# A change to a kernel

A Trainium2 kernel in Tile. Each change is traced through the code before it is run; then its result is given, and at the end why.

## The inputs

From the reference program:

~~~python
D_MODEL = 1024
BATCH = 1
SEQ = 512
DEPTH = 2
N_MIXERS = 2
D_FF = ((8 * D_MODEL // 3 + 127) // 128) * 128
HALF_STEP = 0.5
RMS_EPS = 1e-6
MASK_VALUE = -1e30
NSA_HEAD_DIM = 64
NSA_HEADS = D_MODEL // NSA_HEAD_DIM
NSA_KV_HEADS = NSA_HEADS // 4
NSA_GROUP = NSA_HEADS // NSA_KV_HEADS
CMP_BLOCK = 32
CMP_STRIDE = 16
CMP_HIDDEN = NSA_HEAD_DIM
SEL_BLOCK = 64
N_SELECT = 16
WINDOW = 512
Q_BLOCK = 32
FORCED_SCORE = 1e4
NSA_IN = NSA_HEADS * NSA_HEAD_DIM + 6 * NSA_KV_HEADS * NSA_HEAD_DIM + 3 * NSA_HEADS
RWKV_HEAD_DIM = 64
RWKV_HEADS = D_MODEL // RWKV_HEAD_DIM
DECAY_LORA = max(32, int(round(1.8 * D_MODEL ** 0.5 / 32)) * 32)
AAA_LORA = max(32, int(round(1.8 * D_MODEL ** 0.5 / 32)) * 32)
GATE_LORA = max(32, int(round(0.6 * D_MODEL ** 0.8 / 32)) * 32)
GN_EPS = 64e-5
RWKV_IN = 3 * D_MODEL + DECAY_LORA + AAA_LORA + GATE_LORA
kernel_name = 'hybrid_nsa_rwkv7_macaron_sandwich'
_first_inputs = setup_inputs
_narrow_inputs = setup_inputs
~~~

The reference program's inputs, by name, type and shape:

~~~text
x: float32 [1, 512, 1024]
ffn1_norm_pre: float32 [2, 1024]
ffn1_w_gu: float32 [2, 1024, 5632]
ffn1_w_down: float32 [2, 2816, 1024]
ffn1_norm_post: float32 [2, 1024]
mix_norm_pre: float32 [2, 1024]
nsa_w_in: float32 [1, 1024, 2608]
nsa_pe_k: float32 [1, 32, 64]
nsa_w_ck1: float32 [1, 32, 64, 64]
nsa_w_ck2: float32 [1, 64, 64]
nsa_pe_v: float32 [1, 32, 64]
nsa_w_cv1: float32 [1, 32, 64, 64]
nsa_w_cv2: float32 [1, 64, 64]
nsa_w_out: float32 [1, 1024, 1024]
rwkv_mu: float32 [1, 6, 1024]
rwkv_w_in: float32 [1, 1024, 3360]
rwkv_w0: float32 [1, 1024]
rwkv_w_w2: float32 [1, 64, 1024]
rwkv_a0: float32 [1, 1024]
rwkv_w_a2: float32 [1, 64, 1024]
rwkv_w_g2: float32 [1, 160, 1024]
rwkv_k_k: float32 [1, 1024]
rwkv_k_a: float32 [1, 1024]
rwkv_r_k: float32 [1, 16, 64]
rwkv_gn_w: float32 [1, 1024]
rwkv_gn_b: float32 [1, 1024]
rwkv_w_out: float32 [1, 1024, 1024]
mix_norm_post: float32 [2, 1024]
ffn2_norm_pre: float32 [2, 1024]
ffn2_w_gu: float32 [2, 1024, 5632]
ffn2_w_down: float32 [2, 2816, 1024]
ffn2_norm_post: float32 [2, 1024]
~~~

## The kernel

This version passes the check below. Parts that the changes do not touch are left out, as marked.

~~~python
import math
from itertools import chain
from contextlib import ExitStack
import numpy as np
import concourse.bass as bass
import concourse.tile as tile
from concourse import mybir
from concourse.masks import make_identity
F32 = mybir.dt.float32
F32R = mybir.dt.float32r
AF = mybir.ActivationFunctionType
OP = mybir.AluOpType
AX = mybir.AxisListType
PSUM = bass.MemoryType.PSUM
P = 128
S = 512
D = 1024
KT = D // P
FF = 2816
FT = FF // P
NB = S // P
CH = 1024
TAIL = 3
NRAW = 3
NW = 4
# ... lines 26 to 29 left out
C = 64
GN_EPS = 64e-5
# ... lines 32 to 40 left out
NSP = 9
NSQ = 5
NPT = 6
def weave(first, *others, every=1):
    for i, _ in enumerate(first):
        for g in others:
            if i % every == 0:
                next(g, None)
class Fill:
    def __init__(self, *gs):
        self.all = (i for g in gs for i in g)
# ... lines 52 to 56 left out
class Net:
    def __init__(self, ctx, tc, io):
        self.tc, self.nc, self.io = tc, tc.nc, io
        nc = self.nc
        self.const = ctx.enter_context(tc.tile_pool(name="const", bufs=1))
        self.act = ctx.enter_context(tc.tile_pool(name="act", bufs=1))
        self.ps = ctx.enter_context(tc.tile_pool(name="ps", bufs=4, space=PSUM))
        dram = ctx.enter_context(tc.tile_pool(name="park", bufs=1, space=bass.MemoryType.DRAM))
        self.hpark = dram.tile([S, D], F32, name="hpark")
        self.dram = dram
        self.ident = self.const.tile([P, P], F32, name="ident")
        self.mhalf = self.const.tile([P, 16], F32, name="mhalf")
        nc.vector.memset(self.mhalf, -0.5)
        self.wpool = ctx.enter_context(tc.tile_pool(name="wpool", bufs=1))
        self.chunk = 0
        self.stack = []
        self.turn = {}
        self.kinds = KINDS
        self.pins = {}
        self.first = []
    def cst(self, name):
        c0, n, rows = CONST[name]
# ... lines 79 to 83 left out
    def pop(self, n=1):
        for _ in range(n):
            self.stack.pop().__exit__(None, None, None)
# ... lines 87 to 104 left out
        self.slots = self.push("slots")
    def bank(self, kind="bank"):
        k = self.kinds[kind]
        i = self.turn.get(kind, 0)
        self.turn[kind] = i + 1
        tag = f"p{k[i % len(k)]}"
        return self.ps.tile([P, 512], F32, tag=tag, name=tag, bufs=1)
    def slot(self, dtype=F32, shape=(P, S)):
        return self.slots.tile(list(shape), dtype, tag="slot", name="slot", bufs=self.nslots)
    def small(self, shape, name, bufs=4, dtype=F32):
        return self.work.tile(list(shape), dtype, tag=name, name=name, bufs=bufs)
# ... lines 116 to 133 stand in the diff
            (eng or nc.vector).tensor_sub(lo, raw, hi.bitcast(F32))
        return raw, hi, lo
    def ahead(self, c0):
        c, self.chunk = self.chunk, c0
        for _ in range(4):
            raw = self.raw_weights()
            hi, lo = [[self.slot(F32R) for _ in range(2)] for _ in range(2)]
            for i in range(2):
                self.split(raw[:, S * i:S * i + S], hi[i], lo[i])
            self.first.append((raw, hi, lo))
        self.chunk = c
    def gain(self, name, i, tag):
        g = self.hpool.tile([P, D], F32, tag=tag, name=tag)
        self.nc.sync.dma_start(out=g, in_=self.io[name][i:i + 1, :].to_broadcast([P, D]))
# ... lines 148 to 155 stand in the diff
    def xn(self):
        return self.work.tile([P, D], F32, name="xn", bufs=4)
    def early_pair(self):
        t = self.xn().bitcast(F32R)
        return t[:, 0:S], t[:, S:2 * S]
    def junk(self):
        return self.small([P, 512], "junk", 1)
    def rstd(self, src, half=1.0):
        nc = self.nc
        ss = self.small([P, 2], "ss")
        for q in range(2):
            nc.scalar.activation(self.junk(), src[q], AF.Square, scale=1.0 / (half * math.sqrt(D)),
                                 accum_out=ss[:, q:q + 1])
        r = self.small([P, 2], "rstd")
        nc.vector.tensor_scalar(r[:, 0:1], ss[:, 0:1], ss[:, 1:2], 1e-6 / half ** 2, op0=OP.add, op1=OP.add)
        nc.gpsimd.tensor_tensor(r[:, 1:2], r[:, 0:1], self.mhalf[:, 0:1], op=OP.pow)
        return r[:, 1:2]
    def prenorm(self, b, g, alone=False):
        nc = self.nc
        lo, hi = [slice(q * 512, q * 512 + 512) for q in range(2)]
# ... lines 176 to 184 left out
    def by_feat(self, x, q, kind):
        t = self.bank(kind)
        for j in range(4):
            kt = q * 4 + j
            self.nc.tensor.transpose(t[:, j * P:(j + 1) * P], x[:, kt * P:(kt + 1) * P], self.ident)
        return t.rearrange("p (k c) -> p k c", k=4)
    def to_feat(self, b, x, xh, xl, kind=None):
        for q in range(2):
            tv = self.by_feat(x, q, kind or ("bank", "bank", "sc", "pt")[b])
            ks, tb = slice(q * 4, q * 4 + 4), slice(b * P, b * P + P)
# ... lines 195 to 205 left out
    def to_x(self, name, i, g=None):
        xh = self.act.tile([P, KT, S], F32R, name="xh")
        xl = self.act.tile([P, KT, S], F32R, name="xl")
        g = g or self.gain(name, i, "gpre")
        def after(b, alone=False):
            self.to_feat(b, self.prenorm(b, g, alone), xh, xl)
        return xh, xl, after
    def feat_tile(self, out, xh, xl, w=None, ts=slice(0, S)):
        raw, hi, lo = w or self.weights()
        part = lambda t, k: t[k // 4][:, P * (k % 4):P * (k % 4) + P] if isinstance(t, list) else t[:, P * k:P * k + P]
        for kt in range(KT):
# ... lines 217 to 223 left out
        pb = [self.bank() for _ in range(4)]
        for th in range(2):
# ... lines 226 to 228 left out
    def tok_proj(self, n, src, gpost, half, after, ahead=False):
# ... lines 230 to 292 left out
        sa, sb = self.xn(), self.xn()
        s1, s2, s3, s4 = sa[:, 512:1024], sa[:, 0:512], sb[:, 0:512], sb[:, 512:1024]
        ws = []
        def pair(src, n):
            hi = self.wpool.tile([P, CH], F32R, name="whi", bufs=NW)
# ... lines 298 to 308 left out
        def prod(bank, w, h, x, more=False):
# ... lines 310 to 312 left out
        A, B, E = [self.bank(k) for k in ("sa", "sb", "se")]
        p, q = [self.small([P, S], "sp", NSQ) for _ in range(2)]
        p1, p2, q1, q2 = p[:, 0:H], p[:, H:S], q[:, 0:H], q[:, H:S]
# ... lines 316 to 331 left out
    def ffn(self, xh, xl, gpost, after, ahead=False):
# ... lines 333 to 357 left out
    def nsa(self, xh, xl):
        nc, io = self.nc, self.io
# ... lines 360 to 391 left out
            cw[t] = [self.wpool.tile([P, CH], F32, tag="raw", name="raw", bufs=NRAW).rearrange("p (i c) -> p i c", i=16),
                     loc.tile([P, 16], F32, name=f"cpe{t}"), loc.tile([64, P], F32, name=f"cw2{t}")]
# ... lines 394 to 521 left out
        def turned(g):
            tp = self.bank()
            for b in range(NB):
                nc.tensor.transpose(tp[:, b * P:b * P + P], scs[g][:, b].rearrange("p u n -> p (u n)"), self.ident)
            pcts[g] = scs[g].rearrange("p b u n -> p (b u n)")
            nc.scalar.activation(pcts[g], tp, AF.Copy)
            yield
        def biases(g):
            for u in range(4):
                t = loc.tile([P, S], F32, name="bias", bufs=NBIAS)
# ... lines 532 to 581 left out
        def combine(g):
# ... lines 583 to 594 left out
            for j in range(2):
# ... lines 596 to 602 left out
                for br, dst in ((0, y), (1, o[:, 1, j])):
                    bc = self.bank("sc")
# ... lines 605 to 609 left out
        def steps(*gs):
            for g in gs:
                yield from g
# ... lines 613 to 620 left out
        self.kinds = NSA_KINDS
        bias, sums, ps, os = {}, {}, {}, {}
        fill = Fill(vproj(), gproj(), compressed(0), qproj(2), turned(0), qproj(3), compressed(1), kproj(1, 0), turned(1),
# ... lines 624 to 627 left out
        for r, (g, b, _, brs) in enumerate(rounds):
            ahead, m = iter(()), 0
            if r + 1 < len(rounds):
                f, c, items, _ = rounds[r + 1]
# ... lines 632 to 650 left out
        self.kinds = KINDS
        self.pop(2)
        return opair
    def to_u(self, name, i):
        u = self.act.tile([P, KT, S], F32, tag="xh", name="xh")
        g = self.gain(name, i, "gpre")
        def after(b):
            x = self.prenorm(b, g)
            for q in range(2):
                tv = self.by_feat(x, q, "bank" if b < 2 else ("sc", "pt")[b - 2])
                o = u[:, q * 4:q * 4 + 4, b * P:(b + 1) * P]
                if q or b < 2:
                    self.nc.scalar.activation(o, tv, AF.Copy)
                else:
                    self.nc.vector.tensor_copy(o, tv)
        return u, after
    def rwkv(self, u, layer):
        nc, io = self.nc, self.io
        KAPPA = math.exp(-0.5)
# ... lines 670 to 676 stand in the diff
        vp = self.push("rwkv")
        big = lambda: vp.tile([P, D], F32, tag="big", name="big", bufs=8)
        two = lambda: vp.tile([P, D], F32, tag="two", name="two", bufs=2)
        ab = lambda: vp.tile([P, 4 * D], F32, tag="ab", name="ab", bufs=4)
        tmp = lambda: vp.tile([P, S], F32, name="tmp", bufs=4)
        halves = lambda t: [t.bitcast(F32R)[:, S * i:S * i + S] for i in range(2)]
        self.xn = big
        self.junk = lambda: vp.tile([P, 512], F32, tag="tb", name="junk", bufs=2)
        prm = vp.tile([P, 19 * KT], F32, name="prm")
        nc.sync.dma_start(out=prm[:, 0:12 * KT], in_=io["rwkv_prm"])
        mu = lambda i, kt: prm[:, i * KT + kt:i * KT + kt + 1]
        omu = lambda i, kt: mu(13 + i, kt)
        par = lambda i, j: prm[:, (6 + i) * KT + j:(6 + i) * KT + j + 1]
        W0, A0, KK, KA, RK, GB, OKA = range(7)
        for d, s, n in ((6 + OKA, 6 + KA, 1), (13, 0, 6)):
            nc.vector.tensor_scalar(prm[:, d * KT:(d + n) * KT], prm[:, s * KT:(s + n) * KT], -1.0, 1.0,
# ... lines 693 to 701 stand in the diff
        nc.sync.dma_start(out=ind.rearrange("p k h -> p (k h)"), in_=self.cst("ind"))
        sel = vp.tile([64, CH], F32R, name="sel")
        st = big()
        nc.sync.dma_start(out=st[0:64], in_=self.cst("sel"))
        nc.gpsimd.tensor_copy(sel, st[0:64])
        keep = big()[:, 0:S]
        nc.vector.memset(keep, 1.0)
        nc.vector.memset(keep[:, 0:S:C], 0.0)
        vpark = self.dram.tile([S, D], F32, name="vpark")
        gpark = self.dram.tile([P + 32, S], F32, name="gpark")
# ... lines 712 to 714 left out
        pc = vp.tile([P, KT, NC], F32, name="pc")
        bonx = vp.tile([P, NC, KT, 2], F32, name="bonx")
        v3 = lambda t: t.rearrange("p (c t) -> p c t", t=C)
        turn = [0]
        def either():
            turn[0] += 1
            return nc.vector if turn[0] % 3 else nc.gpsimd
        def mix(i, kt, eng):
            t = big()
            h, l = halves(t)
            x = vp.tile([P, S], F32, tag="tb", name="tb", bufs=2)
            nc.scalar.activation(x, u[:, kt, :], AF.Copy, scale=omu(i, kt))
            nc.vector.scalar_tensor_tensor(x[:, 1:], u[:, kt, 0:S - 1], mu(i, kt), x[:, 1:], op0=OP.mult, op1=OP.add)
            nc.scalar.activation(h, x, AF.Copy)
            eng.tensor_sub(l, x, h.bitcast(F32))
            return h, l
        AB = [[ab().rearrange("p (j c t) -> p j c t", j=4, c=NC) for _ in range(2)] for _ in range(2)]
        sides = lambda j: [t[:, j % 4] for t in AB[j // 4]]
        def decay():
            self.chunk = base
            view = lambda t: t.rearrange("p (k c) -> p k c", k=KT)
            w = view(self.raw_weights())
            wm = [view(self.wpool.tile([P, CH], F32R, name="whi", bufs=NW).bitcast(F32)) for _ in range(2)]
            for r in range(2):
                for i, t in zip((16 + r, 3 + r), wm):
                    m = prm[:, i * KT:(i + 1) * KT].rearrange("p (k o) -> p k o", o=1).to_broadcast([P, KT, 64])
                    nc.vector.tensor_tensor(t[:, :, own[r]], w[:, :, own[r]], m, op=OP.mult)
            pb = self.bank()
            for th in range(2):
                t0 = HS * th
                for kt in range(KT):
                    nc.tensor.matmul(pb[:, t0:t0 + HS], wm[0][:, kt, :], u[:, kt, t0:t0 + HS],
                                     start=kt + th == 0, stop=False, skip_group_check=True)
                t1 = max(t0, 1)
                for kt in range(KT):
                    nc.tensor.matmul(pb[:, t1:t0 + HS], wm[1][:, kt, :], u[:, kt, t1 - 1:t0 + HS - 1],
                                     start=False, stop=th == 1 and kt == KT - 1, skip_group_check=True)
                yield
            xs = halves(big())
            t = tmp()
            nc.scalar.activation(t[0:64], pb[0:64], AF.Tanh)
            for r, src in enumerate((t[0:64], pb[64:128])):
                nc.scalar.activation(xs[r][own[r]], src, AF.Copy)
                nc.vector.tensor_sub(xs[r][own[1 - r]], src, xs[r][own[r]].bitcast(F32))
            self.chunk = base + 3
            w2 = [self.weights() for _ in range(2)]
            for j in range(KT):
                js = slice(j * P, j * P + P)
# ... lines 763 to 781 stand in the diff
            for n, r0, pb in zip((P, 32), (0, P), pbs):
# ... lines 783 to 793 stand in the diff
                em = v3(tmp())
                nc.scalar.activation(em, cum, AF.Exp, scale=kap[:, 0:1])
                nc.scalar.activation(A[:, :, C:], cum, AF.Exp, scale=kap[:, 1:2])
                nc.gpsimd.tensor_mul(A[:, :, 0:C], aa, em)
                nc.vector.tensor_scalar(aa, aa, par(KA, j), par(OKA, j), op0=OP.mult, op1=OP.add)
# ... lines 799 to 811 stand in the diff
                            xs[kt] = mix(i, kt, eng())
                        for n in range(4):
                            ns, ws = slice(P * n, P * n + P), slice(512 * kk + P * n, 512 * kk + P * n + P)
                            if i == 2:
# ... lines 816 to 862 stand in the diff
                    c = HC * th + q % HC
                    for e in range(2):
                        nc.tensor.matmul(gb[own[e], q, :], B[own[e], c, 0:C], A[own[e], c, 0:C], start=True, stop=True)
                gs = vp.tile([P, 2 * HC, C], F32, tag="tb", name="tb", bufs=2)
                nc.vector.tensor_tensor(gs, gb, mask, op=OP.mult)
                nc.sync.dma_start(out=md[th][8 * jp:8 * jp + 8].rearrange("q e s t -> (e s) q t"), in_=gs)
# ... lines 869 to 890 stand in the diff
                    t = vp.tile([P, 256], F32, name="tmpi")[:, 0:n * m].rearrange("p (i k) -> p i k", i=n)
                    nc.gpsimd.tensor_tensor(t, ms[:, j, j + 1:32].rearrange("p (i o) -> p i o", o=1).to_broadcast([P, n, m]),
# ... lines 893 to 911 stand in the diff
                    for i in range(16):
                        for e in range(2):
                            r1, r2 = slice(64 * e, 64 * e + 32), slice(64 * e + 32, 64 * e + 64)
                            q = 16 * h + i
                            if w == 0:
                                nc.tensor.matmul(zv[r2, i, :], mt[r1, i, 32:64], t11[r1, q, :], start=True, stop=True)
                            else:
                                nc.tensor.matmul(zv[r1, i, :], z[r2, q, :], mt[r2, i, 32:64], start=True, stop=True)
                    for e in range(2):
                        r1, r2 = slice(64 * e, 64 * e + 32), slice(64 * e + 32, 64 * e + 64)
                        if w == 0:
# ... lines 923 to 929 stand in the diff
        def bonus():
            bon = self.bank("bon")
            for j in range(KT):
                A, B = sides(j)
                pr = tmp()
                nc.vector.scalar_tensor_tensor(v3(pr), A[:, :, C:], par(RK, j), B[:, :, C:], op0=OP.mult, op1=OP.mult)
                for b in range(NB):
                    nc.tensor.matmul(bon[:, 16 * b + 2 * j:16 * b + 2 * j + 2], pr[:, b * P:b * P + P],
                                     ind[:, j, 2 * j:2 * j + 2], start=True, stop=True)
                yield
            for b in range(NB):
                for r in range(2):
                    nc.vector.tensor_copy(bonx[hi, 2 * b + r].rearrange("p k e -> p (k e)"),
                                          bon[64 * r:64 * r + 64, 16 * b:16 * b + 16])
            yield
        def value(g, b, acc):
            t = tmp()
            if b % 2:
                nc.vector.tensor_copy(t, acc)
# ... lines 949 to 1058 stand in the diff
            raw, wh, wl = self.weights()
            gh, gl = halves(big())
            t = tmp()
            nc.sync.dma_start(out=t, in_=gpark[0:P])
            self.split(t, gh, gl)
            raw = self.raw_weights()
            wr, gr, t = self.wpool.tile([P, CH], F32R, name="whi", bufs=NW), halves(big())[0], tmp()
            for i in range(3):
                nc.sync.dma_start(out=t[32 * i:32 * i + 32], in_=gpark[P:P + 32])
            for x, y, q in ((wr, raw, 2), (gr, t, 1)):
                qs = slice(32 * q, 32 * q + 32)
                nc.scalar.activation(x[0:96], y[0:96], AF.Copy)
                nc.vector.tensor_sub(x[qs], y[qs], x[qs].bitcast(F32))
            terms = ((wh, gh), (wh, gl), (wl, gh), (wr[0:96], gr[0:96]))
            for jp in range(4):
                if jp % 2 == 0:
                    prs = ab().bitcast(F32R).rearrange("p (i w t) -> p i w t", i=4, w=2)
                ys = [tmp() for _ in range(2)]
# ... lines 1077 to 1083 stand in the diff
                        nc.scalar.activation(v3(ys[e][:, HS * th:HS * th + HS]), tv[:, :, e, :], AF.Identity,
                                             bias=par(GB, 2 * jp + e))
                for e in range(2):
                    i = 2 * jp + e
                    gp = self.bank("fin")
                    for n, (w, x) in enumerate(terms):
                        nc.tensor.matmul(gp, w[:, i * P:i * P + P], x, start=n == 0, stop=n == 3)
                    nc.vector.tensor_mul(ys[e], ys[e], gp)
                    pairs[i] = [prs[:, i % 4, w, :] for w in range(2)]
                    self.split(ys[e], *pairs[i])
                yield
# ... lines 1095 to 1112 stand in the diff
            nc.sync.dma_start(out=g, in_=io[nm][layer:layer + 1, :].to_broadcast([P, D]))
            gains.append(g)
        hh = ab().rearrange("p (b d) -> p b d", b=NB)
        self.h = [hh[:, b] for b in range(NB)]
        for b in range(NB):
            nc.sync.dma_start(out=self.h[b], in_=self.hpark[b * P:b * P + P, :])
        fin = finish()
        off = base + 31
        acc = [self.bank("g") for _ in range(4)]
        for kp in range(KT // 2):
            next(fin, None)
            self.chunk = off + kp
            w = self.weights()
            for kk in range(2):
                kt = 2 * kp + kk
                for b in range(NB):
                    self.mm3(acc[b], [t[:, b * P:b * P + P] for t in pairs[kt]],
                             [t[:, 512 * kk:512 * kk + 512] for t in w[1:]], kt == 0, kt == KT - 1)
        weave(fin)
        self.chunk = off + 4
        ws = [self.weights() for _ in range(4)]
        xh, xl = [self.act.tile([P, KT, S], F32R, tag=t, name=t) for t in ("xh", "xl")]
        self.turn["fin"] = 0
        for b in range(NB):
            other = self.bank("fin")
            for kt in range(KT):
# ... lines 1139 to 1144 left out
        self.kinds = KINDS
# ... lines 1146 to 1156 left out
def pack_nsa(w_in):
    q = pack_cols(w_in, 0, 8)
    kc, vc, ks, _, kw, _ = [pack_cols(w_in, 1024 + 256 * i, 2) for i in range(6)]
# ... lines 1160 to 1169 left out
def _consts():
# ... lines 1171 to 1186 left out
    ind = (h == 2 * p + (i // 64)[:, :, None]).astype(f)
    parts["ind"] = ind.reshape(P, KT * 32)
    sel = np.zeros((P, KT, P), f)
# ... lines 1190 to 1199 left out
CONST = {}
# ... lines 1201 to 1209 left out
    w2 = np.stack([np.concatenate([w, w]) for w in (w_w2, w_a2)])
# ... lines 1211 to 1222 left out
        xh, xl, after = net.to_x("ffn1_norm_pre", 0, g)
# ... lines 1224 to 1302 left out
    io = {k: nc.dram_tensor(f"in_{k}", v.shape, mybir.dt.from_np(v.dtype), kind="ExternalInput").ap()
          for k, v in arrays.items()}
# ... lines 1305 to 1309 left out
~~~

## The check

Each version is built for the chip and then run in the instruction-level simulator with its race detector on. The run must end, and the outputs must be finite and agree with the reference within bounds. A version can fail by a data race, a semaphore race, a deadlock, NaN or inf, wrong values, a read of memory that it has not written, or a refusal by the build. The simulator fills memory that was never written with NaN and refuses most reads of bytes that still belong to an earlier tile. Tile gives a tile its slot at its first write; tiles of one tag take their slots in the order in which the code first writes them, while other ready work may be reordered; a deadlock over slots is found when the kernel is built. The race detector takes semaphore waits and drains, with what follows from them, as order. Queue order serves between TensorE's matmuls and transposes, except in the row-tile case below; on another engine it does not order a compute instruction's write after an earlier compute instruction's read, whatever the distance. It also counts as data races, when nothing orders them, two engines on one PSUM bank and 32-partition quadrant, reads included; two matmuls from different row tiles of one tiling mode into one bank and quadrant; and two Pool instructions in which different Q7 cores both read or both write the same 16 partitions, the cores being counted from each operand's start partition. A wait on an engine's compute instruction covers its earlier compute instructions. Most reads of SBUF or PSUM bytes last written under another tensor's name are refused, padding included.

## Change 1, to the kernel above

~~~diff
--- before.py
+++ after.py
@@ -116,18 +116,19 @@
     def raw_weights(self, raw=None):
         if raw is None:
             raw = self.wpool.tile([P, CH], F32, name="raw", bufs=NRAW)
-        self.nc.sync.dma_start(out=raw, in_=self.io["wpack"][self.chunk])
+        self.last_raw = self.nc.sync.dma_start(out=raw, in_=self.io["wpack"][self.chunk])
         self.chunk += 1
         return raw
-    def weights(self, eng=None, pins=()):
+    def weights(self, eng=None, pins=(), raw=None):
         nc = self.nc
-        raw = self.raw_weights()
+        if raw is None:
+            raw = self.raw_weights()
         hi = self.wpool.tile([P, CH], F32R, name="whi", bufs=NW)
         lo = self.wpool.tile([P, CH], F32R, name="wlo", bufs=NW)
         with ExitStack() as ctx:
             for a, _ in pins:
                 ctx.enter_context(self.tc.issue_after(a.ins))
-            nc.scalar.activation(hi, raw, AF.Copy)
+            self.last_hi = nc.scalar.activation(hi, raw, AF.Copy)
         with ExitStack() as ctx:
             for _, b in pins:
                 ctx.enter_context(self.tc.issue_after(b.ins))
@@ -148,8 +149,9 @@
         return g
     def mm3(self, out, lhs, rhs, start, stop, more=False):
         for i, (a, b) in enumerate(((0, 0), (0, 1), (1, 0))):
-            self.nc.tensor.matmul(out, lhs[a], rhs[b], start=start and i == 0, stop=stop and i == 2,
-                                  skip_group_check=more)
+            m = self.nc.tensor.matmul(out, lhs[a], rhs[b], start=start and i == 0, stop=stop and i == 2,
+                                      skip_group_check=more)
+        return m
     def split(self, src, hi, lo, eng=None):
         i = self.nc.scalar.activation(hi, src, AF.Copy)
         return i, (eng or self.nc.vector).tensor_sub(lo, src, hi.bitcast(F32))
@@ -670,7 +672,7 @@
         NC, HC, HS = S // C, S // C // 2, S // 2
         base = self.chunk
         self.kinds = {"bank": (0, 1, 2, 3, 4, 5), "low": (3, 4, 5, 6), "ot": (6, 7), "bon": (7,), "iv": (6, 7),
-                      "g": (0, 1, 2, 3), "yb": (4, 5), "sb": (6, 7), "fin": (4, 5, 6, 7)}
+                      "g": (0, 1), "tr": (2, 3), "y": (4, 5), "d": (6, 7), "fin": (4, 5, 6, 7)}
         self.kinds.update({f"f{b}": (b, 4 + b) for b in range(NB)})
         self.turn = {}
         self.open_work()
@@ -693,9 +695,6 @@
                                     op0=OP.mult, op1=OP.add)
         own = [slice(0, 64), slice(64, 128)]
         lo, hi = own
-        gnw = vp.tile([P, 512], F32, name="gnw")
-        for e in range(2):
-            nc.sync.dma_start(out=gnw[own[e], :], in_=io["rwkv_gnw"][e:e + 1, :].to_broadcast([64, 512]))
         tri = vp.tile([P, 2 * C], F32, name="tri")
         nc.sync.dma_start(out=tri, in_=self.cst("tri"))
         ind = vp.tile([P, KT, 32], F32, name="ind")
@@ -763,19 +762,20 @@
                 pw, pa = [self.bank("low") for _ in range(2)]
                 for r, out in enumerate((pw, pa)):
                     nc.tensor.matmul(out, w2[r][1][:, js], xs[r], start=True, stop=False)
-                    nc.tensor.matmul(out, w2[r][2][own[r], js], xs[r][own[r]], start=False, stop=True)
+                    nc.tensor.matmul(out, w2[r][2][:, js], xs[r], start=False, stop=True)
                 B = sides(j)[1]
                 nc.scalar.activation(cums[j], pw, AF.Sigmoid, bias=par(W0, j))
                 nc.scalar.activation(B[:, :, C:], v3(pa), AF.Sigmoid, bias=par(A0, j))
                 nc.vector.tensor_tensor_scan(cums[j], keep, cums[j], 0.0, OP.mult, OP.add)
                 yield
+        gx, gs = [], []
         def gate():
             self.chunk = base + 1
             part = lambda t, kt, n: t[:, kt * P:kt * P + n]
             ws = [self.weights() for _ in range(2)]
             pbs = [self.bank() for _ in range(2)]
             for kt in range(KT):
-                x = mix(5, kt, nc.gpsimd)
+                x = gx[kt]
                 for n, w, pb in zip((P, 32), ws, pbs):
                     self.mm3(pb[0:n], [part(t, kt, n) for t in w[1:]], x, kt == 0, kt == KT - 1)
                 yield
@@ -783,11 +783,15 @@
                 t = tmp()
                 nc.scalar.activation(t[0:n], pb[0:n], AF.Sigmoid)
                 nc.sync.dma_start(out=gpark[r0:r0 + n], in_=t[0:n])
+                gs.append(t[0:n, S - 1:S])
         def decays():
             kap = self.small([P, 2], "kap", 1)
             last = sides(KT - 1)[1][:, NC - 1, 2 * C - 1:]
             for i, k in enumerate((KAPPA, -KAPPA)):
                 nc.vector.tensor_scalar(kap[:, i:i + 1], last, 0.0, k, op0=OP.mult, op1=OP.add)
+                for g in gs:
+                    n = g.shape[0]
+                    nc.vector.scalar_tensor_tensor(kap[0:n, i:i + 1], g, 0.0, kap[0:n, i:i + 1], op0=OP.mult, op1=OP.add)
             for j in range(KT):
                 A, B = sides(j)
                 cum, aa = v3(cums[j]), B[:, :, C:]
@@ -799,13 +803,19 @@
                 nc.gpsimd.tensor_mul(aa, aa, em)
                 nc.gpsimd.tensor_copy(pc[:, j, :], A[:, :, 2 * C - 1])
                 yield
-        def dense(i, off, evict, eng, other=iter(())):
+        anchor, raws = {}, {}
+        def load(n):
+            if n not in raws:
+                self.chunk = base + n
+                raws[n] = self.raw_weights()
+            return raws.pop(n)
+        def dense(i, off, evict, eng, other=iter(()), done=None):
             xs = {}
             for g in range(2):
                 acc = [self.bank() for _ in range(4)]
                 for kp in range(KT // 2):
-                    self.chunk = base + off + 4 * g + kp
-                    w = self.weights()
+                    w = self.weights(raw=load(off + 4 * g + kp))
+                    anchor["act"], anchor["sp"] = self.last_hi, self.last_raw
                     for kk in range(2):
                         kt = 2 * kp + kk
                         if g == 0:
@@ -816,47 +826,49 @@
                                 lhs, rhs = [t[:, ns] for t in xs[kt]], [t[:, 512 * kk:512 * kk + 512] for t in w[1:]]
                             else:
                                 lhs, rhs = [t[:, ws] for t in w[1:]], xs[kt]
-                            self.mm3(acc[n], lhs, rhs, kt == 0, kt == KT - 1)
+                            anchor["pe"] = self.mm3(acc[n], lhs, rhs, kt == 0, kt == KT - 1)
                         next(other, None)
                         yield
                 for n in range(4):
                     evict(g, n, acc[n])
                     yield
-        n2 = []
+                if done:
+                    yield from done(g)
+        n2 = {}
         def key(g, n, acc):
             j = 4 * g + n
             A, B = sides(j)
-            if j == 0:
-                n2.append(self.bank("bon"))
+            if n == 0:
+                n2[g] = self.bank("bon")
             sq, kk = tmp(), v3(tmp())
             nc.scalar.activation(sq, acc, AF.Square, scale=par(KK, j))
             nc.scalar.activation(kk, v3(acc), AF.Copy, scale=par(KK, j))
             nc.vector.tensor_mul(B[:, :, C:], B[:, :, C:], v3(acc))
-            nc.tensor.matmul(n2[0][0:32, :], ind[:, j, :], sq, start=j == 0, stop=j == KT - 1)
+            nc.tensor.matmul(n2[g][0:32, :], ind[:, j, :], sq, start=n == 0, stop=n == 3)
             nc.gpsimd.tensor_mul(B[:, :, 0:C], kk, A[:, :, 0:C])
             nc.gpsimd.tensor_copy(A[:, :, 0:1], kk[:, :, 0:1])
             nc.vector.tensor_mul(A[:, :, 1:C], kk[:, :, 1:], A[:, :, C:2 * C - 1])
-        rinv = vp.tile([64, S], F32R, name="rinv")
-        def root():
-            t = tmp()[0:32]
-            nc.scalar.activation(t, n2[0][0:32, :], AF.Sqrt)
+        def root(g, ts=slice(0, S)):
+            t = tmp()[0:32, ts]
+            r = rinv[g][:, ts]
+            nc.scalar.activation(t, n2[g][0:32, ts], AF.Sqrt)
             nc.vector.tensor_scalar(t, t, 1e-12, None, op0=OP.max)
             nc.vector.reciprocal(t, t)
-            self.split(t, rinv[0:32], rinv[32:64])
-        def normalise(th):
-            cs = slice(HC * th, HC * th + HC)
-            for j in range(KT):
-                pb = self.bank("ot")[:, 0:HS]
-                nc.tensor.matmul(pb, sel[:, j * P:j * P + P], rinv[:, HS * th:HS * th + HS], start=True, stop=True)
+            self.split(t, r[0:32], r[32:64])
+        def normalise(g, c0, n):
+            cs, ts = slice(c0, c0 + n), slice(c0 * C, (c0 + n) * C)
+            for j in range(4 * g, 4 * g + 4):
+                pb = self.bank("ot")[:, 0:n * C]
+                nc.tensor.matmul(pb, sel[:, j * P:j * P + P], rinv[g][:, ts], start=True, stop=True)
                 A, B = sides(j)
-                nc.vector.tensor_mul(B[:, cs, 0:C], B[:, cs, 0:C], v3(pb))
-                nc.vector.tensor_mul(A[:, cs, 0:C], A[:, cs, 0:C], v3(pb))
+                for t in (B, A):
+                    nc.vector.tensor_mul(t[:, cs, 0:C], t[:, cs, 0:C], v3(pb))
                 yield
-        md = {}
-        def systems(th):
-            md[th] = self.dram.tile([32, 2, C, C], F32, name=f"md{th}")
+        md = [self.dram.tile([32, 2, C, C], F32, name=f"md{th}") for th in range(2)]
+        rinv = [vp.tile([64, S], F32R, name="rinv", bufs=2) for _ in range(2)]
+        def systems(g, th):
             mask = tri[:, 0:C].rearrange("p (o t) -> p o t", o=1).to_broadcast([P, 2 * HC, C])
-            for jp in range(KT // 2):
+            for jp in range(2 * g, 2 * g + 2):
                 gb = self.bank("ot").rearrange("p (q t) -> p q t", t=C)
                 for q in range(2 * HC):
                     A, B = sides(2 * jp + q // HC)
@@ -869,22 +881,23 @@
                 yield
         inv = [[wide[:, D * (2 * th + h):D * (2 * th + h) + D].rearrange("p (q t) -> p q t", t=C) for h in range(2)]
                for th in range(2)]
-        def invert(th):
-            td = self.dram.tile([2, P, 1024], F32, name=f"td{th}")
-            iv = lambda n: two().rearrange("p (q t) -> p q t", q=32)
-            hq = [slice(0, 16), slice(16, 32)]
-            ms = iv("ms")
-            for k in range(2):
-                ks = slice(32 * k, 32 * k + 32)
-                nc.sync.dma_start(out=ms[64 * k:64 * k + 64], in_=md[th][:, :, ks, ks].rearrange("q e s t -> (q e) s t"))
-            T = iv("T")
-            nc.gpsimd.memset(T, 0.0)
-            nc.gpsimd.memset(T.rearrange("p i k -> p (i k)")[:, 0:1024:33], 1.0)
+        iv = lambda: two().rearrange("p (q t) -> p q t", q=32)
+        hq = [slice(0, 16), slice(16, 32)]
+        Ts = {}
+        def corners(th):
             for h, mt in enumerate(inv[th]):
                 for e in range(2):
                     nc.sync.dma_start(out=mt[64 * e:64 * e + 32, :, 32:64],
                                       in_=md[th][hq[h], e, 0:32, 32:64].rearrange("q s t -> s q t"))
                     nc.gpsimd.memset(mt[64 * e + 32:64 * e + 64, :, 0:32], 0.0)
+        def blocks(th):
+            ms = iv()
+            for k in range(2):
+                ks = slice(32 * k, 32 * k + 32)
+                nc.sync.dma_start(out=ms[64 * k:64 * k + 64], in_=md[th][:, :, ks, ks].rearrange("q e s t -> (q e) s t"))
+            T = Ts[th] = iv()
+            nc.gpsimd.memset(T, 0.0)
+            nc.gpsimd.memset(T.rearrange("p i k -> p (i k)")[:, 0:1024:33], 1.0)
             for j in range(31):
                 n, m = 31 - j, j + 1
                 with self.tc.high_priority():
@@ -893,19 +906,27 @@
                                             T[:, j:j + 1, 0:m].to_broadcast([P, n, m]), op=OP.mult)
                     nc.gpsimd.tensor_tensor(T[:, j + 1:32, 0:m], T[:, j + 1:32, 0:m], t, op=OP.subtract)
                 yield
-            tt = iv("tt")
+        def whole(th):
+            with ExitStack() as ctx:
+                for i in anchor.values():
+                    ctx.enter_context(self.tc.issue_after(i.ins))
+                double(th)
+        def double(th):
+            td = self.dram.tile([2, P, 1024], F32, name=f"td{th}")
+            T = Ts[th]
+            tt = iv()
             nc.scalar.activation(tt, T.rearrange("p i k -> p k i"), AF.Copy)
             nc.sync.dma_start(out=td[1], in_=T.rearrange("p i k -> p (i k)"))
             nc.sync.dma_start(out=td[0], in_=tt.rearrange("p k i -> p (k i)"))
             tv = td.rearrange("w (b q e) (k i) -> w b e k q i", b=2, e=2, k=32)
-            t11 = iv("t11")
+            t11 = iv()
             for e in range(2):
                 nc.sync.dma_start(out=t11[64 * e:64 * e + 32], in_=tv[1, 0, e])
                 for h, mt in enumerate(inv[th]):
                     for k in range(2):
                         r0 = 64 * e + 32 * k
                         nc.sync.dma_start(out=mt[r0:r0 + 32, :, 32 * k:32 * k + 32], in_=tv[0, k, e, :, hq[h], :])
-            z = iv("z")
+            z = iv()
             for w in range(2):
                 for h, mt in enumerate(inv[th]):
                     zv = self.bank("iv").rearrange("p (q t) -> p q t", q=16)
@@ -923,7 +944,6 @@
                             nc.scalar.activation(z[r2, hq[h], :], zv[r2], AF.Copy)
                         else:
                             nc.scalar.activation(mt[r1, :, 32:64], zv[r1], AF.Copy, scale=-1.0)
-                    yield
         def receive(g, n, acc):
             A = sides(4 * g + n)[0]
             nc.vector.tensor_mul(A[:, :, C:], A[:, :, C:], v3(acc))
@@ -949,110 +969,139 @@
             else:
                 nc.scalar.activation(t, acc, AF.Copy)
             nc.sync.dma_start(out=vpark[b * P:b * P + P, 512 * g:512 * g + 512], in_=t)
-        St, yn, bv, lss = {}, {}, {}, {}
-        room = {}
-        def place(k, at, n):
-            return room[0][:, at + n * k:at + n * k + n]
-        def X(hf, c):
-            return place((2 * c + hf) % 4, 0, 512).rearrange("p (j e d) -> p j e d", j=4, e=2)
-        def quad(k, at):
-            return place(k, at, 256).rearrange("p (j d) -> p j d", j=4)
-        def load_step(hf, c):
+        NU, NX = 2 * NC, 6
+        heads = [(j, e) for j in range(4) for e in range(2)]
+        St, yn, bv, Gm, Tt, Y, Dn, rm, vr, vs = [{} for _ in range(10)]
+        mask = vp.tile([P, P], F32, name="mask")
+        nc.vector.tensor_copy(mask, tri)
+        nc.vector.memset(mask[lo, 0:C], 0.0)
+        quad = lambda t: t.rearrange("p (j d) -> p j d", j=4)
+        bc = lambda t: t.rearrange("p (j o) -> p j o", o=1).to_broadcast([P, 4, C])
+        def places():
+            t = self.act.tile([P, KT * S], F32, tag="xh", name="xh")
+            X = [t[:, 512 * i:512 * i + 512].rearrange("p (j e d) -> p j e d", j=4, e=2) for i in range(NX)]
+            nc.gpsimd.memset(t[lo, 0:512 * NX], 0.0)
+            t = t[:, 512 * NX:]
+            for h in range(2):
+                St[h], rm[h] = quad(t[:, 512 * h:512 * h + 256]), quad(t[:, 512 * h + 256:512 * h + 512])
+            more = [tmp() for _ in range(4)]
+            s1 = [quad(more[2][:, 256 * h:256 * h + 256]) for h in range(2)]
+            nc.sync.dma_start(out=more[3][0:64], in_=io["rwkv_gnw"][0:1, :].to_broadcast([64, 512]))
+            nc.sync.dma_start(out=more[3][64:128], in_=io["rwkv_gnw"][1:2, :].to_broadcast([64, 512]))
+            for h in range(2):
+                Y[h], Dn[h] = self.bank("y"), self.bank("d")
+            return X, s1, [quad(more[i // 2][:, 256 * (i % 2):256 * (i % 2) + 256]) for i in range(4)], more[3]
+        def products(u):
+            c, hf = divmod(u, 2)
             A, B = AB[hf]
-            la, lb = lss[hf, c] = [big().rearrange("p (n t) -> p n t", n=8) for _ in range(2)]
-            for e in range(2):
-                nc.sync.dma_start(out=la[lo, e:8:2, :], in_=A[own[e], :, c, :])
             gb = [self.bank("g") for _ in range(2)]
             for j in range(4):
                 for e in range(2):
                     nc.tensor.matmul(gb[e][:, j * P:j * P + P], B[own[e], j, c, :], A[own[e], j, c, :],
                                      start=True, stop=True)
-            mask = tri.rearrange("p (o t) -> p o t", o=1).to_broadcast([P, 4, P])
+            return gb
+        def masked(u, gb):
+            gm = Gm[u] = big().rearrange("p (e j t) -> p e j t", e=2, j=4)
             for e in range(2):
-                gv = gb[e].rearrange("p (j t) -> p j t", j=4)
-                nc.vector.tensor_tensor(la[hi, e:8:2, :], gv[hi], mask[hi], op=OP.mult)
-                nc.vector.tensor_tensor(lb[lo, 4:8, C * e:C * e + C], gv[lo, :, C:], mask[lo, :, C:], op=OP.mult)
-            tp = self.bank("g")
+                nc.vector.tensor_tensor(gm[:, e], gb[e].rearrange("p (j t) -> p j t", j=4),
+                                        mask.rearrange("p (o t) -> p o t", o=1).to_broadcast([P, 4, P]), op=OP.mult)
+        def turned(u):
+            c, hf = divmod(u, 2)
+            if hf == 0:
+                Tt[c] = big()
+            tp = self.bank("tr")
             for j in range(4):
-                nc.tensor.transpose(tp[:, j * P:j * P + P], B[:, j, c, :], self.ident)
-            nc.scalar.activation(lb[:, 0:4, :], tp.rearrange("p (j t) -> p j t", j=4), AF.Copy)
-        def open_step(hf, c):
-            x = X(hf, c)
-            if c == 0:
-                nc.gpsimd.memset(x[lo], 0.0)
-            nc.sync.dma_start(out=x[hi].rearrange("p j e d -> p (j e d)"),
+                nc.tensor.transpose(tp[:, j * P:j * P + P], AB[hf][1][:, j, c, :], self.ident)
+            nc.scalar.activation(Tt[c][:, 512 * hf:512 * hf + 512], tp, AF.Copy)
+        def given(u, x):
+            c, hf = divmod(u, 2)
+            out = quad(Dn[hf][:, 0:256])
+            for j, e in heads:
+                nc.tensor.matmul(out[own[e], j, :], Gm[u][:, e, j, 0:C], x[:, j, e, :], start=j == 0, stop=c == 0 and j == 3,
+                                 skip_group_check=True)
+        def cycle(u, X, s1, bvs, gw):
+            c, hf = divmod(u, 2)
+            now, old = 0 <= u < NU, 0 <= u - 1 < NU
+            lc, lh = divmod(u - 1, 2)
+            if old:
+                x = X[(u - 1) % NX]
+                sa = quad(Dn[lh][:, 256:512])
+                for j, e in heads:
+                    nc.tensor.matmul(sa[own[e], j, :], inv[lc // HC][lh][own[e], HC * j + lc % HC, :], rm[lh][own[e], j, :],
+                                     start=True, stop=True)
+                for e in range(2):
+                    nc.scalar.activation(x[lo, :, e, :], sa[own[e]], AF.Copy)
+            if now:
+                A = AB[hf][0]
+                if c:
+                    for i, out in ((0, quad(Dn[hf][:, 0:256])), (C, quad(Y[hf][:, 0:256]))):
+                        for j, e in heads:
+                            nc.tensor.matmul(out[own[e], j, :], A[own[e], j, c, i:i + C], St[hf][own[e], j, :],
+                                             start=i > 0 and j == 0, stop=i == 0 and j == 3, skip_group_check=True)
+                nc.scalar.activation(rm[hf], quad(Dn[hf][:, 0:256]), AF.Copy, scale=-1.0)
+            if old:
+                if lc < NC - 1:
+                    ds = quad(Dn[lh][:, 256:512])
+                    for j, e in heads:
+                        nc.tensor.matmul(ds[own[e], j, :], Tt[lc][:, 512 * lh + P * j + C * e:512 * lh + P * j + C * e + C],
+                                         x[:, j, e, :], start=True, stop=True)
+                y = quad(Y[lh][:, 0:256])
+                for j, e in heads:
+                    nc.tensor.matmul(y[own[e], j, :], Gm[u - 1][:, e, j, C:], x[:, j, e, :], start=lc == 0 and j == 0, stop=j == 3,
+                                     skip_group_check=True)
+                if lc < NC - 1:
+                    t = ds
+                    if lc:
+                        t = s1[lh]
+                        nc.vector.tensor_add(t, St[lh], ds)
+                    pcb = pc[:, 4 * lh:4 * lh + 4, lc:lc + 1].to_broadcast([P, 4, C])
+                    nc.vector.tensor_mul(St[lh], t, pcb)
+                sm = self.small([P, 4], "gs")
+                nc.vector.tensor_reduce(sm, y, axis=AX.X, op=OP.add)
+                nc.vector.tensor_scalar(sm, sm, -1.0 / C, None, op0=OP.mult)
+            if u + 1 < NU:
+                given(u + 1, X[(u + 1) % NX])
+                d, h = divmod(u + 1, 2)
+                bv[u + 1] = bvs[(u + 1) % 4]
+                for e in range(2):
+                    bx = bonx[hi, d, 4 * h:4 * h + 4, e:e + 1].to_broadcast([64, 4, C])
+                    nc.gpsimd.tensor_tensor(bv[u + 1][own[e]], X[(u + 1) % NX][hi, :, e, :], bx, op=OP.mult)
+            k = u - 2
+            if 0 <= k < NU:
+                vr[k] = self.small([P, 4], "gv")
+                for j in range(4):
+                    nc.scalar.activation(self.small([P, C], "gsq", 2), yn[k][:, j, :], AF.Square, accum_out=vr[k][:, j:j + 1])
+                nc.vector.tensor_scalar(vr[k], vr[k], 1.0 / C, GN_EPS, op0=OP.mult, op1=OP.add)
+                vs[k] = self.small([P, 4], "gr")
+                nc.gpsimd.tensor_tensor(vs[k], vr[k], self.mhalf[:, 0:4], op=OP.pow)
+            k = u - 3
+            if 0 <= k < NU:
+                nc.vector.tensor_tensor(yn[k], yn[k], bc(vs[k]), op=OP.mult)
+                nc.vector.tensor_tensor(yn[k], yn[k], gw.rearrange("p (k d) -> p k d", k=KT)[:, 4 * (k % 2):4 * (k % 2) + 4, :],
+                                        op=OP.mult)
+                nc.gpsimd.tensor_tensor(yn[k], yn[k], bv[k], op=OP.add)
+            if u + 2 < NU:
+                turned(u + 2)
+                masked(u + 2, products(u + 2))
+            if old:
+                th, cl = divmod(lc, HC)
+                if cl == 0:
+                    yt[th, lh] = (two if th else big)().rearrange("p (c j d) -> p c j d", c=HC, j=4)
+                yn[u - 1] = yt[th, lh][:, cl]
+                for j in range(4):
+                    nc.scalar.activation(yn[u - 1][:, j, :], y[:, j, :], AF.Identity, bias=sm[:, j:j + 1])
+        yt = {}
+        def fetch(u, X):
+            c, hf = divmod(u, 2)
+            nc.sync.dma_start(out=X[u % NX][hi].rearrange("p j e d -> p (j e d)"),
                               in_=vpark[c * C:c * C + C, hf * 512:hf * 512 + 512])
-            bv[hf, c] = quad((2 * c + hf) % 4, 2048)
-            for e in range(2):
-                bx = bonx[hi, c, 4 * hf:4 * hf + 4, e:e + 1].to_broadcast([64, 4, C])
-                nc.gpsimd.tensor_tensor(bv[hf, c][own[e]], x[hi, :, e, :], bx, op=OP.mult)
-        def step(hf, c):
-            th, cl = divmod(c, HC)
-            heads = [(j, e) for j in range(4) for e in range(2)]
-            x = X(hf, c)
-            la, lb = lss[hf, c]
-            yb = self.bank("yb")[:, 0:256].rearrange("p (j d) -> p j d", j=4)
-            sb = self.bank("sb").rearrange("p (w j d) -> p w j d", w=2, j=4)
-            sa, ds = sb[:, 0], sb[:, 1]
-            for j, e in heads:
-                nc.tensor.matmul(ds[own[e], j, :], la[:, 2 * j + e, 0:C], x[:, j, e, :], start=True, stop=True)
-            rhs = quad(hf, 3072)
-            nc.scalar.activation(rhs, ds, AF.Copy, scale=-1.0)
-            for j, e in heads:
-                nc.tensor.matmul(yb[own[e], j, :], la[:, 2 * j + e, C:], x[:, j, e, :], start=j == 0, stop=False)
-            for j, e in heads:
-                nc.tensor.matmul(sa[own[e], j, :], inv[th][hf][own[e], HC * j + cl, :], rhs[own[e], j, :],
-                                 start=True, stop=True)
-            for e in range(2):
-                nc.scalar.activation(x[lo, :, e, :], sa[own[e]], AF.Copy)
-            if c < NC - 1:
-                for j, e in heads:
-                    nc.tensor.matmul(ds[own[e], j, :], lb[:, j, C * e:C * e + C], x[:, j, e, :], start=True, stop=True)
-                pcb = pc[:, 4 * hf:4 * hf + 4, c:c + 1].to_broadcast([P, 4, C])
-                xn = X(hf, c + 1)
-                s1 = quad(hf, 3584)
-                t = ds
-                if c:
-                    nc.vector.tensor_add(s1, s1, ds)
-                    t = s1
-                for e in range(2):
-                    nc.vector.tensor_mul(xn[lo, :, e, :], t[own[e]], pcb[own[e]])
-                (nc.gpsimd if c else nc.vector).tensor_mul(s1, t, pcb)
-            for j, e in heads:
-                nc.tensor.matmul(yb[own[e], j, :], lb[lo, 4 + j, C * e:C * e + C], x[lo, j, e, :], start=False, stop=j == 3)
-            if cl == 0:
-                yn[th, hf] = (two if th else big)().rearrange("p (c j d) -> p c j d", c=HC, j=4)
-            nc.scalar.activation(yn[th, hf][:, cl], yb, AF.Copy)
-        def norm(hf, c):
-            th, cl = divmod(c, HC)
-            bc = lambda t: t.rearrange("p (j o) -> p j o", o=1).to_broadcast([P, 4, C])
-            yc = yn[th, hf][:, cl]
-            sm = self.small([P, 4], "gs")
-            nc.vector.tensor_reduce(sm, yc, axis=AX.X, op=OP.add)
-            nc.vector.tensor_scalar(sm, sm, -1.0 / C, None, op0=OP.mult)
-            nc.vector.tensor_tensor(yc, yc, bc(sm), op=OP.add)
-            sq = self.small([P, 4, C], "gsq", 1)
-            nc.scalar.activation(sq, yc, AF.Square)
-            vr = self.small([P, 4], "gv")
-            nc.vector.tensor_reduce(vr, sq, axis=AX.X, op=OP.add)
-            nc.vector.tensor_scalar(vr, vr, 1.0 / C, GN_EPS, op0=OP.mult, op1=OP.add)
-            rs = self.small([P, 4], "gr")
-            nc.gpsimd.tensor_tensor(rs, vr, self.mhalf[:, 0:4], op=OP.pow)
-            nc.vector.tensor_tensor(yc, yc, bc(rs), op=OP.mult)
-            nc.vector.tensor_tensor(yc, yc, gnw.rearrange("p (k d) -> p k d", k=KT)[:, 4 * hf:4 * hf + 4, :], op=OP.mult)
-            nc.gpsimd.tensor_tensor(yc, yc, bv[hf, c], op=OP.add)
-        def run():
-            for c in range(NC):
-                for hf in range(2):
-                    load_step(hf, c)
-                    open_step(hf, c)
-                with self.tc.high_priority():
-                    for hf in range(2):
-                        step(hf, c)
-                        if c:
-                            norm(hf, c - 1)
-            for hf in range(2):
-                norm(hf, NC - 1)
+        def run(X, s1, bvs, gw):
+            E = mybir.EngineType
+            with self.tc.manual_schedule(engines={E.PE, E.DVE, E.Activation, E.Pool}):
+                for u in range(-1, NU + 3):
+                    if u >= 1 and u + NX - 1 < NU:
+                        fetch(u + NX - 1, X)
+                    cycle(u, X, s1, bvs, gw)
         pairs = {}
         def finish():
             self.chunk = base + 29
@@ -1077,7 +1126,7 @@
                 for th in range(2):
                     tp = self.bank("fin")
                     for c in range(HC):
-                        yv = yn[th, jp // 2][:, c, 2 * (jp % 2):2 * (jp % 2) + 2, :]
+                        yv = yt[th, jp // 2][:, c, 2 * (jp % 2):2 * (jp % 2) + 2, :]
                         nc.tensor.transpose(tp[:, c * P:c * P + P], yv.rearrange("p j d -> p (j d)"), self.ident)
                     tv = tp.rearrange("p (c e t) -> p c e t", c=HC, e=2)
                     for e in range(2):
@@ -1095,18 +1144,39 @@
         def steps(*gs):
             for g in gs:
                 yield from g
-        weave(decay())
-        weave(gate())
-        weave(steps(dense(1, 5, key, either, decays())))
-        root()
-        weave(steps(normalise(0), systems(0)))
+        low = decay()
+        next(low)
+        gx.extend(mix(5, kt, nc.vector) for kt in range(KT))
+        weave(low, gate())
         vec = lambda: nc.vector
-        fill = steps(normalise(1), systems(1), dense(0, 13, receive, vec), bonus(), dense(2, 21, value, vec))
-        weave(invert(0), fill)
-        weave(invert(1), fill)
+        def heads_of(g):
+            if g == 0:
+                root(0)
+                yield from normalise(0, 0, NC)
+                yield from steps(systems(0, 0), systems(0, 1))
+        weave(steps(dense(1, 5, key, vec, decays(), heads_of)))
+        for th in range(2):
+            root(1, slice(HS * th, HS * th + HS))
+            weave(normalise(1, HC * th, HC))
+            weave(systems(1, th))
+            corners(th)
+        weave(blocks(0), dense(0, 13, receive, vec))
+        weave(bonus())
+        fill = dense(2, 21, value, vec)
+        for _ in range(9):
+            next(fill)
+        whole(0)
+        weave(blocks(1), fill)
         weave(fill)
-        room[0] = self.act.tile([P, KT * S], F32, tag="xh", name="xh")
-        run()
+        X, *places = places()
+        for u in range(NX):
+            fetch(u, X)
+        for u in range(2):
+            turned(u)
+            masked(u, products(u))
+        self.kinds["iv"] = (2, 3)
+        whole(1)
+        run(X, *places)
         gains = []
         for nm in ("mix_norm_post", "ffn2_norm_pre"):
             g = big()
~~~

### Trace

1. The diff in order.
 - `raw_weights`, `weights(raw=)`, `mm3`: keep the last instruction and accept a ready raw tile.
 - `self.kinds`: "g" goes from (0, 1, 2, 3) to (0, 1). "yb" and "sb" go; "tr" (2, 3), "y" (4, 5) and "d" (6, 7) come.
 - `gnw` is removed; its data moves to `more[3]`, a `tmp` tile.
 - `decay`: the second matmul takes all 128 rows. `gate` reads the list `gx` and appends to `gs`; `decays` reads `gs`.
 - `dense` gains `load`, `anchor` and `done`. `key`, `root`, `normalise` and `systems` work per head group `g`, with `n2[g]` on "bon" (p7).
 - `invert` becomes `corners`, `blocks`, `whole` and `double`.
 - The scan becomes `places`, `products`, `masked`, `turned`, `given`, `cycle`, `fetch` and `run`, under `manual_schedule`.
 - `finish` reads `yt`. The driver is rewritten and sets `self.kinds["iv"] = (2, 3)`.

2. Names. `St, yn, bv, Gm, Tt, Y, Dn, rm, vr, vs` is ten names for `range(10)`. `yt = {}` follows the body of `cycle` but precedes the call of `run`. `X, *places = places()` rebinds the function name after its one call. `systems` assigns its own `gs` and `mask`, so the outer ones are untouched. No name is read unset.

3. `gx` and the "big" slots. `gx.extend(mix(5, kt, nc.vector) for kt in range(KT))` takes 8 "big" tiles while `keep` holds one of `bufs=8`. Can `gx[7]` block for ever? It needs `gx[0]` released, whose last reader is the first `mm3` group of `gate`, which needs only gate weights. The tile `xs` in `decay` then needs `gx[1]`, released the same way. The weights wait for `wm`, whose matmuls need nothing of `gx`. The chain has no cycle.

4. `gs` before `decays`. `decay` has 9 yields left after `next(low)` (one for th=1, eight for j). `weave(low, gate())` therefore steps `gate` nine times: eight kt trips and the tail. `gs.append(t[0:n, S - 1:S])` has run before `decays` starts. The reads cover partitions 0:n, written by the Sigmoid. Two of the four `tmp` slots are held until `kap`, and the loop of `decay` takes no further `tmp`.

5. `n2[1]` on p7 against "ot" (6, 7). With th=0, `root(1, ...)` reads the first half, then `normalise(1, 0, HC)` wants p7 while the second `root(1, ...)` still has to read `n2[1]`. Is that a cycle? The later Sqrt needs only `n2[1]` and a `tmp` slot, not the result of any "ot" tile on p7. It is other ready work and may be moved ahead, so this is not a certain deadlock.

6. Scan slots. At cycle u the "big" tiles alive are about three `Gm` (u, u+1, u+2 around the hand-over), two `Tt` and two `yt[0, lh]`. The total is within 8. `X` has six places; `fetch(u + NX - 1, X)` refills the place of u-1 before `cycle(u)` reads it. At u=1, `fetch(6, X)` writes `X[0][hi]`, and only afterwards does the `old` branch read `X[0]` for unit 0. Would that hand unit 0 the values of unit 6? (1 + 6 - 1) is 6, and 6 % 6 is 0, while `x = X[(u - 1) % NX]` is `X[0]`. This must be settled.

7. Correction to step 6 on the guard. `u + NX - 1 < NU` at u=1 is 6 < 16, so the fetch is taken. The initial loop `for u in range(NX): fetch(u, X)` loads units 0 to 5. In `cycle(1)`, `ds` and `y` multiply by `x[:, j, e, :]`, all 128 rows, so rows 64:128 should hold V of unit 0. By text order `fetch(6)` precedes those reads and overwrites V of unit 0. The DMA queue is outside the `manual_schedule` engine set, but dependencies follow the access order of the code, so the later reads take unit 6's values. As printed this feeds unit 0's state update the V of unit 6, which would be a wrong-value fault, and it recurs for u=1 to 10. It shows only if the kernel runs.

8. The "g" banks after the scan. `products` takes two per unit, which (0, 1) serves. The unchanged end of `rwkv` says `acc = [self.bank("g") for _ in range(4)]`. `bank` computes `k[i % len(k)]` with `bufs=1`, and only "iv" is changed before this point. The scan takes pairs, so the turn is even and `acc` becomes p0, p1, p0, p1. Thus `acc[0]` and `acc[2]` share one slot, as do `acc[1]` and `acc[3]`.

9. All four are open at once: for each kt, `for b in range(NB): self.mm3(acc[b], ..., kt == 0, kt == KT - 1)`. The first write of `acc[2]` (kt=0) needs `acc[0]` released, while `acc[0]` is still written at kt=1 to 7 and must be evicted afterwards. If PE keeps code order, this is a cycle at once.

10. Can reordering save it? Suppose all `acc[0]` and `acc[1]` matmuls run first. The "whi" slots (NW = 4) hold `wh`, `wr`, kp0 and kp1. `finish` then frees two for kp2 and kp3. Each of kp0 to kp3 stays unreleased until `acc[2]` and `acc[3]` read it.
 `ws = [self.weights() for _ in range(4)]` needs those same slots, so `ws[0]` waits for kp0, which waits for `acc[2]`, which waits for the release of `acc[0]`.
 The eviction of `acc[0]` stands in partly omitted lines, beside `other = self.bank("fin")`. The norm helper `rstd` squares `src[0]` and `src[1]`, both 512-column halves, so the norm of block 0 should need `other`, which needs `ws`. The cycle likely closes in this order too. The pairing `f{b}: (b, 4 + b)` agrees that accumulator b was meant for bank b.

11. Other places, briefly. The `decay` matmul over all rows of `xs[r]` reads both halves, written by the copy and the subtraction. The `rinv[g]` halves are written by `root` before `normalise` reads them. `GpSimd` work in `cycle` touches only SBUF tiles, so the PSUM rule of the Trainium skill is kept. `memset(mask[lo, 0:C], 0.0)` follows the copy on the same tile and is tracked.

12. Weighing. The two-bank "g" with four open accumulators is a slot cycle found while the kernel is built, before any value exists. The possible V overwrite of step 7 could only appear in a run, so it ranks second. The forecast is a deadlock over PSUM slots p0 and p1 at build time.

Verdict before the run: it deadlocks (chance of passing: 3 in 100).

### Result

The version deadlocked.

~~~text
DeadlockException: Deadlock detected!
Tile p1_18903 (needed by I-18975, InstMatmult from kernel.py::152) is waiting for a slot of tag 'p1' (without tag= or offset=, a tile's tag is its name) of pool 'ps' (bufs=1); all of that tag's slots are held by p1_18901.
Tile whi_19179 (needed by I-19181, InstActivation from kernel.py::131) is waiting for a slot of tag 'whi' (without tag= or offset=, a tile's tag is its name) of pool 'wpool' (bufs=4); all of that tag's slots are held by whi_18962, whi_19024, whi_19087, whi_19149.
Tile raw_19195 (needed by I-19196, InstDMACopy from kernel.py::119) is waiting for a slot of tag 'raw' (without tag= or offset=, a tile's tag is its name) of pool 'wpool' (bufs=3); all of that tag's slots are held by raw_19177, raw_19183, raw_19189.
If the tiles on a line above must be live at the same time, raise bufs= for their tag or give some of them another tag.
  line 1376, in kernel: with tile.TileContext(nc, schedule_with_timeline_sim=True) as tc:
~~~

## Trying a fix

Steps 8 to 10 found it: p1_18903 is `acc[3]`, p1_18901 `acc[1]`; whi_19179 waits behind. Restoring four banks cures it. Step 7's `fetch` overwrite is likewise real. So is the same slip in `bvs`: unit u+1 overwrites unit u-3, since (u+1)%4 equals (u-3)%4, before its addition.

~~~diff
--- before.py
+++ after.py
@@ -1060,4 +1060,10 @@
                 nc.vector.tensor_reduce(sm, y, axis=AX.X, op=OP.add)
                 nc.vector.tensor_scalar(sm, sm, -1.0 / C, None, op0=OP.mult)
+            k = u - 3
+            if 0 <= k < NU:
+                nc.vector.tensor_tensor(yn[k], yn[k], bc(vs[k]), op=OP.mult)
+                nc.vector.tensor_tensor(yn[k], yn[k], gw.rearrange("p (k d) -> p k d", k=KT)[:, 4 * (k % 2):4 * (k % 2) + 4, :],
+                                        op=OP.mult)
+                nc.gpsimd.tensor_tensor(yn[k], yn[k], bv[k], op=OP.add)
             if u + 1 < NU:
                 given(u + 1, X[(u + 1) % NX])
@@ -1075,10 +1081,4 @@
                 vs[k] = self.small([P, 4], "gr")
                 nc.gpsimd.tensor_tensor(vs[k], vr[k], self.mhalf[:, 0:4], op=OP.pow)
-            k = u - 3
-            if 0 <= k < NU:
-                nc.vector.tensor_tensor(yn[k], yn[k], bc(vs[k]), op=OP.mult)
-                nc.vector.tensor_tensor(yn[k], yn[k], gw.rearrange("p (k d) -> p k d", k=KT)[:, 4 * (k % 2):4 * (k % 2) + 4, :],
-                                        op=OP.mult)
-                nc.gpsimd.tensor_tensor(yn[k], yn[k], bv[k], op=OP.add)
             if u + 2 < NU:
                 turned(u + 2)
@@ -1100,7 +1100,7 @@
             with self.tc.manual_schedule(engines={E.PE, E.DVE, E.Activation, E.Pool}):
                 for u in range(-1, NU + 3):
+                    cycle(u, X, s1, bvs, gw)
                     if u >= 1 and u + NX - 1 < NU:
                         fetch(u + NX - 1, X)
-                    cycle(u, X, s1, bvs, gw)
         pairs = {}
         def finish():
@@ -1189,4 +1189,6 @@
         fin = finish()
         off = base + 31
+        self.kinds["g"] = (0, 1, 2, 3)
+        self.turn["g"] = 0
         acc = [self.bank("g") for _ in range(4)]
         for kp in range(KT // 2):
~~~

Each accumulator gets its own bank; the reset puts `acc[b]` on bank b, where 34 earlier turns would have begun at p2. Banks 2 and 3 are free of "tr" and "iv" by then. `fetch` now follows the last read of unit u-1, and unit u+5 is first read four cycles later. The old `bv` is added before its place is rewritten. No tile is added. A fault in left-out lines, or a race hidden by the deadlock, remains the risk. Chance of passing: 77 in 100.

The patched version passed the check.

The run confirms that four banks end the slot deadlock and that the patched version meets the bounds; it was not run on a chip. No run tested the `fetch` and `bv` hunks alone, so they rest on the code. The patch cures the faults and adds no general order. It gives up the early issue of each `fetch`, which now follows its `cycle` in the code; the reworked scan stays.

## Why change 1 failed

A slot of a tag with `bufs=1` must be released before the next tile of that tag takes it; the message states this. Four sums open together, each in its own tile of a tag with `bufs=1`, therefore need four tags. Before the change "g" was (0, 1, 2, 3), which gave them that. `products` takes two "g" banks in each of its 17 calls (units 0 and 1 in the driver, units 1 to 15 in `cycle`), so under (0, 1) the sums repeat p0 and p1.

For the two faults in the values the rule is another: Tile keeps the order of conflicting accesses in which the code writes them. A place that is reused in turn must be rewritten after the last read of its old contents in the text. An overwrite placed too early is then ordered correctly and still gives wrong values, with no race.

On a chip. The build stops while the instructions are being ordered, so no program exists and nothing reaches a chip.

The trace in hindsight. The forecast was right. Steps 8 and 9 decided it: 2 × 17 takes leave the turn even. Step 10's four held "whi" slots match the message; its eviction of `acc[0]` rested on left-out lines. Step 9's "If PE keeps code order" was only conditional; the message names p1, not p0, and whether `acc[2]` ever got p0 is not shown.

Step 3 is false in "The weights wait for `wm`" if it means the gate weights: two `wm` tiles and two gate "whi" tiles make 4, which is NW, so they need not wait for it.

The second fault, in step 7, is sound from the code (u from 1 to 10), but no run showed it alone. The patched version calls `cycle` before `fetch`. The trace missed a third fault, also never shown alone: `cycle` writes `bv[u + 1]` into the place of `bv[u - 3]` before the `k = u - 3` branch reads the old value (u from 3 to 14). The patched version moves that branch ahead of the write. The pass also settles step 5's doubt.

To carry over. When a change narrows the bank list of a kind such as "g", look for every remaining call of `bank` with that kind, unchanged ones included, and count how many of those tiles are open at once against the new list.
